# A change to a kernel

A Trainium2 kernel in raw Bass. Each change is traced through the code before it is run; then its result is given, and at the end why.

## The inputs

From the reference program:

~~~python
D_MODEL = 1024
BATCH = 1
SEQ = 256
DEPTH = 2
N_MIXERS = 2
N_HEADS = 16
HEAD_DIM = D_MODEL // N_HEADS
MOBA_BLOCK = 256
MOBA_TOPK = 3
Q_CHUNK = 32
ROPE_THETA = 10000.0
CONV_WIDTH = 3
D_FF = 2816
RMS_EPS = 1e-6
NEG_INF = -1e30
N_CONV_LAYERS = (DEPTH + 1) // 2
N_ATTN_LAYERS = DEPTH // 2
DEPTH_2 = 1
HEAD_DIM_2 = 64
Q_BLOCK = 128
EPS = 1e-6
NEG = -1e30
FORCE_SCORE = 1e4
SB_HEADS = 8
SB_W = SB_HEADS * HEAD_DIM_2
NSA_HEADS = 8
NSA_GROUPS = 2
NSA_HPG = NSA_HEADS // NSA_GROUPS
NSA_W = NSA_HEADS * HEAD_DIM_2
NSA_KV_W = NSA_GROUPS * HEAD_DIM_2
CMP_LEN = 32
CMP_STRIDE = 16
SEL_BLOCK = 64
SEL_TOPN = 4
WINDOW = 256
HGRN_HEADS = 4
HGRN_DK = 128
HGRN_DV = 128
HGRN_K_W = HGRN_HEADS * HGRN_DK
HGRN_V_W = HGRN_HEADS * HGRN_DV
HGRN_CHUNK = 64
N_BRANCH = 3
IN_SPLITS = (SB_W, SB_W, SB_W, NSA_W, 6 * NSA_KV_W, 3 * NSA_HEADS, HGRN_K_W, HGRN_K_W, HGRN_V_W, HGRN_V_W, N_BRANCH * D_MODEL)
IN_WIDTH = sum(IN_SPLITS)
PEER_HEADS = 8
PEER_NKEYS = 128
PEER_TOPK = 16
def setup_inputs(seed=0):
    out = dict(first_inputs(seed))
    for name, value in second_inputs(seed + 1).items():
        if name != "x":
            out[name + "_2"] = value
    return out
def setup_inputs(seed=0):
    import zlib
    import numpy as np
    out = dict(_drawn_inputs(seed))
    spreads = {}
    factors = {'ffn_norm': 3.174,
     'norm_mix_2': 6.92,
     'norm_ffn_2': 64.0,
     'nsa_cmp_pe_2': 31.928,
     'hgrn_norm_2': 24.224,
     'norm_final_2': 8.1}
    for name, (base, spread) in spreads.items():
        noise = np.random.default_rng([zlib.crc32(name.encode()), seed]).standard_normal(out[name].shape)
        drawn = base * np.exp(spread * noise) if base else spread * noise
        out[name] = jnp.asarray(drawn.astype(out[name].dtype))
    for name, factor in factors.items():
        out[name] = (out[name] * factor).astype(out[name].dtype)
    return out
~~~

## The kernel

This version passes the check below. Parts that the changes do not touch are left out, as marked.

~~~python
import numpy as np
import concourse.bass as bass
from concourse import mybir
F32 = mybir.dt.float32
F32R = mybir.dt.float32r
F16 = mybir.dt.float16
U32 = mybir.dt.uint32
ALU = mybir.AluOpType
ACT = mybir.ActivationFunctionType
AX = mybir.AxisListType
P = 128
T = 256
D = 1024
KD = D // P
FF = 2816
NF = FF // P
HD = 64
# ... lines 18 to 20 left out
RING = 3
LEVELS = [1 << l for l in range(8)]
NKEY = 128
TOPK = 16
PH = 8
# ... lines 26 to 35 left out
NPAR = _o
CPARTS = [("ident", P), ("iota", P), ("iota16", TOPK), ("swap", P), ("cos", T), ("sin", T),
          ("causal", SC3), ("strict", SC3), ("behind", P), ("cmpbias", 8 * 2 * CMP), ("pairs", (len(LEVELS) - 2) * P), ("rowok", 2)]
COFF = {}
_o = 0
for _n, _w in CPARTS:
    COFF[_n] = _o
    _o += _w
NCON = _o
class Step:
    def __init__(self, s, stride=0, i=None):
        self.s, self.stride, self.i = s, stride, i
    def lin(self, a, b=0):
        v = a * self.s + b
        return v if self.i is None else self.i * (a * self.stride) + v
    def mod(self, n, a=1, b=0):
        assert self.i is None or (a * self.stride) % n == 0
        return (a * self.s + b) % n
class Chain:
    def __init__(self, eng, sem):
        self.eng, self.sem, self.n, self.per, self.i = eng, sem, 0, 0, None
    def mark(self, ins):
        ins.then_inc(self.sem, 1)
        self.n += 1
        return self.n
# ... lines 61 to 63 left out
    def link(self, ins):
        self.mark(ins)
        self.need()
def steps(eng, chain, lo, hi, body, fn, first=0, per=0):
# ... lines 68 to 88 left out
    at, out = 0, {}
# ... lines 90 to 96 left out
CH = chunk_plan()
UP0, DOWN0 = CH["peer"], CH["peer"] + NKEY
# ... lines 99 to 105 left out
def build(nc, stream, xT, par, con, alibi_t, wg, wcmpk, wcmpv, peT, subk, fin2, y):
    def sem(name):
        return nc.alloc_semaphore(name)
    def sb(name, shape, dt=F32):
        return nc.alloc_sbuf_tensor(name, shape, dt)
    base = (nc.sbuf_base + 63) // 64 * 64
# ... lines 112 to 129 left out
        def take(self, *dims, parts=P, dt=F32):
            o = self.at
            size = int(np.prod(dims)) // (2 if dt == F16 else 1)
            self.at += (size + 7) // 8 * 8
            assert self.at <= self.end, (self.at, self.end)
            return at(o, *dims, parts=parts, dt=dt)
    l_ = Area(0)
    raw = l_.take(RING, D)
    w_hi, w_lo = l_.take(RING, D, dt=F32R), l_.take(RING, D, dt=F32R)
    x = l_.take(KD, T)
    O_HH = l_.at
# ... lines 141 to 147 stand in the diff
    cons = l_.take(NCON)
    A0 = l_.at
# ... lines 150 to 152 left out
    def par_(name, a, n=1):
        return tabs[:, bass.ds(a + POFF[name], n)]
    ident = con_("ident")
    ps = nc.alloc_psum_tensor("ps", [P, 8, 512], F32)
    acc = ps[:, 0:4, :]
    acc_tok = acc.rearrange("p (c h) f -> p c (h f)", c=2)
    f_ = Area(END - 8 * T)
    conv_g, conv_u, copied, rope_a, rope_b = f_.take(T), f_.take(T), f_.take(2, T), f_.take(T), f_.take(T)
    silu_o, z_f = f_.take(T), f_.take(T)
# ... lines 162 to 165 left out
    O_ATT = m_.at
# ... lines 167 to 173 left out
    O_OT = m_.at
# ... lines 175 to 178 left out
    wg_s = m_.take(KD, 24)
# ... lines 180 to 186 stand in the diff
    kc, vc = c_.take(2, CMP, parts=HD), c_.take(2, HD, parts=CMP)
# ... lines 188 to 197 left out
    part = at(O_ATT + 4 * T, 2, T)
    hq, hf, hg, hi = (hfeat[:, 4 * i:4 * i + 4, :] for i in range(4))
# ... lines 200 to 212 left out
    t_q, t_s = t_.take(PH, T), t_.take(32, NKEY)
# ... lines 214 to 229 left out
    ez = [(z_hi, z_lo), (at(O_NORM, T, dt=F32R), at(O_NORM + T, T, dt=F32R))]
    y_out = at(O_HH, 2, D)
    fin_row = at(O_HH + 2 * D, D)
    y_sum, y_mean, y_r = (at(O_HH + 3 * D + 8 * i, 2) for i in range(3))
    s_x = sem("x_loaded")
    s_par = sem("params_loaded")
    s_con = sem("constants_loaded")
    s_small = sem("gate_weights_loaded")
    s_cmp = sem("compression_loaded")
    s_keys = sem("sub_keys_loaded")
    keys_zeroed = sem("sub_keys_zeroed")
    ring_full = [sem(f"ring_full{r}") for r in range(RING)]
    chunk_done = sem("chunk_multiplied")
    pair_done = sem("last_down_pair_summed")
    s_ones = sem("ones_written")
    x_part = sem("x_part_updated")
    sq_part = sem("square_ready")
    sum_ready = sem("square_sum_ready")
    rms_ready = sem("rms_ready")
    h_tile = sem("h_tile_ready")
    h_part = sem("h_pair_split")
    hi_part = sem("h_pair_hi")
    x_normed = sem("x_normed")
# ... lines 253 to 258 stand in the diff
    tile_copied = sem("tile_copied")
    conv_g_done = sem("conv_g_done")
    conv_u_done = sem("conv_u_done")
    c_copied = sem("c_copied")
    silu_done = sem("silu_done")
    z_ready = sem("z_ready")
# ... lines 265 to 289 left out
    tk_pe, tk_act, tk_dve = sem("topk_tensor_stage"), sem("topk_scalar_stage"), sem("topk_vector_stage")
# ... lines 291 to 296 left out
    NCH = CH["end"]
# ... lines 298 to 300 left out
    TC = {"qkv": 0, "p_split": 24, "p_tok": 40, "p_feat": 46, "pq": 62}
    def bank(par, sub):
        return ps[:, 4 + 2 * par + sub // 2, (sub % 2) * T:(sub % 2) * T + T]
    def stream_all(sp):
        def one(st):
            r = st.mod(RING)
# ... lines 307 to 315 stand in the diff
        r = st.mod(RING, a, b)
        v = 16 * ((a * st.s + b) // RING + 1)
        act.wait_ge(ring_full[r], v if st.i is None else st.i * (16 * (a * st.stride // RING)) + v)
        nc.scalar.activation(w_hi[:, r, :], raw[:, r, :], ACT.Copy).then_inc(hi_done, 1)
# ... lines 320 to 322 left out
    def split_lo(dve, st, a, b):
        if st.i is None and a * st.s + b >= NCH:
            return
        r = st.mod(RING, a, b)
        dve.wait_ge(hi_done, st.lin(a, b + 1))
        nc.vector.tensor_tensor(w_lo[:, r, :], raw[:, r, :], w_hi[:, r, :].bitcast(F32), ALU.subtract)\
            .then_inc(lo_done[r], 1)
    def walk_act(act, st, a, b):
        act.wait_ge(chunk_done, st.lin(a, b + 1))
        split_hi(act, st, a, b + RING)
    def walk_dve(dve, st, a, b):
        split_lo(dve, st, a, b + RING)
    def range_act(act, lo, hi):
        steps(act, None, lo, hi, RING, lambda st: walk_act(act, st, 1, 0), first=lo + 1)
    def range_dve(dve, lo, hi):
        steps(dve, None, lo, hi, RING, lambda st: walk_dve(dve, st, 1, 0))
    def arrived(pe, st, a, b):
        r = st.mod(RING, a, b)
        pe.wait_ge(lo_done[r], lo_count(st, a, b))
        return r
    def exact(out, lhs, rhs, start, stop, **kw):
        nc.tensor.matmul(out, lhs[0], rhs[0], start=start, stop=False, **kw)
        nc.tensor.matmul(out, lhs[0], rhs[1], start=False, stop=False, **kw)
        return nc.tensor.matmul(out, lhs[1], rhs[0], start=False, stop=stop, **kw)
    def transposed(out, v, unit):
        return nc.tensor.transpose(out, v, unit)
    def wt(r, k):
        return w_hi[:, r, k * P:k * P + P], w_lo[:, r, k * P:k * P + P]
    def up(pe, slot, out, k0=0, nk=KD, rhs=(h_hi, h_lo), r0=0, inc=True, hwait=None):
        for k in range(nk):
            if hwait is not None and k % 2 == 0:
                pe.wait_ge(h_part, hwait + k // 2 + 1)
            ins = exact(out, wt(slot, k0 + k), (rhs[0][:, r0 + k, :], rhs[1][:, r0 + k, :]), k == 0, k == nk - 1)
        if inc:
            ins.then_inc(chunk_done, 1)
# ... lines 358 to 364 left out
    def up_at(name, per, j, u):
        return per, CH[name] + u - (1 if j > 0 else 0)
# ... lines 367 to 405 left out
                                               ALU.mult, ALU.mult).then_inc(y_normed, 1)
# ... lines 407 to 485 stand in the diff
        else:
            dve.wait_ge(chunk_done, last)
        nc.vector.tensor_tensor(x[:, 2 * k:2 * k + 2, :], x[:, 2 * k:2 * k + 2, :],
                                acc[:, k, :].rearrange("p (a t) -> p a t", a=2), ALU.add).then_inc(x_part, 1)
# ... lines 490 to 492 left out
    def split_pe(pe):
        g, c = TC["p_split"], CH["p_split"]
        def folded(v, b):
            for j in range(2):
                ins = nc.tensor.matmul(ps[:, b, 0:T], ones[:, 0:P], v[:, j, :], start=j == 0, stop=j == 1)
            ins.then_inc(sum_ready, 1)
        for n in range(16):
            pe.wait_ge(tile_copied, g + n - 1)
            r = arrived(pe, Step(n), 1, c)
# ... lines 502 to 509 stand in the diff
                folded(sq, 7)
# ... lines 511 to 513 left out
        gates_pe(pe)
# ... lines 515 to 526 stand in the diff
            split_hi(act, Step(n), 1, CH["p_split"] + RING)
            if n < 4:
# ... lines 529 to 561 stand in the diff
            walk(n)
# ... lines 563 to 570 left out
        dve.wait_ge(sum_ready, 6)
        nc.vector.tensor_tensor(conv_u, ps[:, 5, 0:T], conv_g, ALU.mult).then_inc(square_scaled, 1)
        walk(7)
        walk(8)
# ... lines 575 to 584 stand in the diff
            if k == 3:
                walk(9)
        walk(10)
        dve.wait_ge(h_tile, 2 * (HP[5] + 4))
# ... lines 589 to 594 left out
        def scale(i):
            dve.wait_ge(tile_copied, TC["p_split"] + 4 * i + 4)
            nc.vector.tensor_tensor(heads[:, 8 * i:8 * i + 8, :], heads[:, 8 * i:8 * i + 8, :],
                                    both[0:HD].unsqueeze(1).broadcast_to([HD, 8, T]), ALU.mult).then_inc(heads_scaled, 1)
# ... lines 599 to 605 stand in the diff
        scale(2)
        walk_dve(dve, Step(0), 1, CH["p_tok"])
        scale(3)
    def split_z(dve, dc, st, name, per, n, last=False):
# ... lines 610 to 617 left out
    def conv(dve, dc, dst, src, wname, tap0):
        yield nc.vector.tensor_scalar(dst, src, par_(wname, tap0 + 2), None, ALU.mult)
        yield nc.vector.scalar_tensor_tensor(dst[:, 1:T], src[:, 0:T - 1], par_(wname, tap0 + 1), dst[:, 1:T],
                                             ALU.mult, ALU.add)
        yield nc.vector.scalar_tensor_tensor(dst[:, 2:T], src[:, 0:T - 2], par_(wname, tap0), dst[:, 2:T],
                                             ALU.mult, ALU.add)
    def ffn_dve(dve, dc, name, wname, sems0):
        n = NF
        def one(st, last=False):
# ... lines 627 to 630 left out
            dve.wait_ge(chunk_done, st.lin(a, b + 1))
# ... lines 632 to 639 stand in the diff
# ... lines 640 to 642 left out
            next(cg).then_inc(conv_g_done, 1)
# ... lines 644 to 653 left out
        def one(st):
            for u in range(2):
                walk_act(act, st, *up_at(name, 3, st.s, u))
            act.wait_ge(conv_g_done, st.lin(1, sems0 + 1))
            nc.scalar.activation(silu_o, conv_g, ACT.Silu).then_inc(silu_done, 1)
            if st.s >= 1:
                walk_act(act, st, *down_at(name, 3, NF, st.s))
        steps(act, None, 0, NF, 2, one, first=2)
    def sc_dve(dve, dc):
        def one(st, last=False):
            par = st.mod(2)
            for u in range(3):
# ... lines 666 to 679 stand in the diff
    def sc_act(act):
        def one(st):
            for u in range(2):
                walk_act(act, st, *up_at("sc", 4, st.s, u))
            if st.s >= 1:
                act.wait_ge(z_ready, st.lin(1))
            nc.scalar.activation(silu_o, bank(st.mod(2), 1), ACT.Copy).then_inc(c_copied, 1)
            walk_act(act, st, *up_at("sc", 4, st.s, 2))
# ... lines 688 to 700 stand in the diff
            pe.wait_ge(tile_copied, g - 1 + i if i < 2 else g - 2 + 2 * i)
            if i == 0 and hwait is not None:
                pe.wait_ge(h_part, hwait + 4)
            for u in range(2):
                r = arrived(pe, Step(skip + 2 * i + u), 1, CH[name])
                for c in range(2):
                    for k in range(4):
                        hk = tuple(h[:, 4 * u + k, c * P:c * P + P] for h in (h_hi, h_lo))
                        wk = tuple(w[:, r, k * T:k * T + T] for w in (w_hi, w_lo))
# ... lines 710 to 736 stand in the diff
# ... lines 737 to 740 left out
# ... lines 741 to 751 stand in the diff
            if st.s >= 2:
                act.wait_ge(rope_done, st.lin(1, -1))
# ... lines 754 to 759 stand in the diff
# ... lines 760 to 762 left out
            dc.mark(nc.vector.tensor_tensor(rope_a, copied[:, st.mod(2), :], con_("cos"), ALU.mult))
# ... lines 764 to 767 left out
        steps(dve, dc, 0, 16, 6, one, first=4, per=2)
    def heads_pool(pool, base, n, q):
        def one(st):
            if base + st.s >= 2:
                pool.wait_ge(s_ready, st.lin(1, base - 1))
            nc.gpsimd.tensor_copy(a_q[:, st.mod(2), :], q(st)).then_inc(q_staged, 1)
        steps(pool, None, 0, n, 2, one, first=2)
    def prev(st, n=1):
        return Step(st.s - n, st.stride, st.i)
    def head_stages_pe(pe, base, k, v, q=None):
# ... lines 778 to 805 left out
    def heads_pe(pe, base, n, k, v, q=None, beside=None):
        scores, turn, values = head_stages_pe(pe, base, k, v, q)
        def one(st):
            if st.s < n:
                scores(st)
            if beside is not None and st.s < n:
                beside(pe, st.s)
            if 2 <= st.s <= n + 1:
                turn(prev(st, 2))
            if st.s >= 3:
                values(prev(st, 3))
        steps(pe, None, 0, n, 2, one, first=n if q else 4)
# ... lines 818 to 824 left out
    def soft_act(act, base, n, loop=True, beside=None):
# ... lines 826 to 840 left out
        steps(act, None, 0, n, 2, one, first=2 if loop else n)
        one(Step(n))
        one(Step(n + 1))
    def soft_dve(dve, dc, base, n, bias, out, loop=True, beside=None):
# ... lines 845 to 859 left out
        def one(st):
            if st.s < n:
                score(st)
            if st.s >= 3:
                rows(prev(st, 3))
            if beside is not None:
                beside(dve, st.s)
        steps(dve, dc, 0, n, 2, one, first=4 if loop else n, per=1)
# ... lines 868 to 873 left out
    def gate_pe(pe, g, lo=0, hi=KD):
# ... lines 875 to 999 left out
    def head_cols(st, o=0):
        return otok[:, :, bass.ds(st.lin(HD, o), HD)]
    def rows_soft(st, o):
        dst = head_cols(st)
# ... lines 1004 to 1016 left out
    def turn_out_dve(dve, base):
        for g in range(4):
            dve.wait_ge(ot_copied, base + g + 1)
            nc.vector.tensor_tensor(oT_lo[:, 2 * g:2 * g + 2, :], ps[:, 4 + g, :].rearrange("p (a t) -> p a t", a=2),
                                    oT_hi[:, 2 * g:2 * g + 2, :].bitcast(F32), ALU.subtract).then_inc(ot_split, 1)
    def wo_pe(pe):
        for j in range(KD):
            pe.wait_ge(ot_split, j // 2 + 1)
# ... lines 1025 to 1031 stand in the diff
                                       start=(k == 0), stop=(k == KD - 1))
# ... lines 1033 to 1054 left out
        for dst, hd in ((blk_k, 24), (blk_v, 26)):
# ... lines 1056 to 1147 left out
        ac.link(nc.scalar.activation(h_tmp, h_tmp, ACT.Exp, scale=-1.0))
# ... lines 1149 to 1153 left out
        nc.scalar.activation(h_tmp, h_tmp, ACT.Ln, bias=1.0).then_inc(hg_act_s, 1)
# ... lines 1155 to 1207 left out
        nc.scalar.activation(h_tmp, h_tmp, ACT.Exp, scale=-0.5).then_inc(hg_act_s, 1)
# ... lines 1209 to 1367 left out
    def merged_dve(dve, dc, j):
        hi_, lo_ = ez[j % 2]
# ... lines 1370 to 1384 left out
    def peer_turn_pe(pe):
        pe.wait_ge(tk_dve, 2)
        for i in range(3):
            for c in range(2):
                ins = transposed(ps[:, i, c * P:c * P + P], t_key[:, i, c, :], ident)
# ... lines 1390 to 1395 stand in the diff
                ins = nc.tensor.matmul(ps[:, 4 * c + a // 2, (a % 2) * T:(a % 2) * T + T], t_q[:, a, c * P:c * P + P],
# ... lines 1397 to 1399 left out
    def peer_top_act(act):
# ... lines 1401 to 1407 stand in the diff
            for at0 in (0, 8):
# ... lines 1409 to 1496 left out
        ins.then_inc(gm_done, 1)
# ... lines 1498 to 1504 stand in the diff
        if n == 0:
# ... lines 1506 to 1515 left out
        steps(pe, None, 0, NB, 6, second, first=2)
# ... lines 1517 to 1520 left out
        steps(pe, None, 0, NB, 6, third, first=2)
# ... lines 1522 to 1524 left out
        def one(st):
            act.wait_ge(chunk_done, st.lin(1, UP0 + 1))
            nc.scalar.activation(emap[:, st.lin(1), :], ps[:, 4 + st.mod(2), 0:T], ACT.Gelu).then_inc(gelu_done, 1)
            split_hi(act, st, 1, UP0 + RING)
# ... lines 1529 to 1537 left out
        def z(st, gates=None):
# ... lines 1539 to 1546 left out
        steps(act, None, 1, HALF, 6, z, first=2)
# ... lines 1548 to 1551 left out
    def peer_dve(dve, dc):
# ... lines 1553 to 1568 left out
        steps(dve, dc, 0, NB, 6, second, first=1, per=2)
# ... lines 1570 to 1577 left out
        def third(st, last=False):
# ... lines 1579 to 1590 left out
        def fourth(st):
            z_rest(st, 1, 0)
            walk_dve(dve, st, 1, DOWN0 - 2)
# ... lines 1594 to 1605 stand in the diff
                    sp.wait_ge(y_normed, 2 * c + h + 1)
                    sp.dma_start(y[:, c, h * 512:h * 512 + 512], y_out[:, c, h * 512:h * 512 + 512]).then_inc(s_y, 16)
            sp.wait_ge(s_y, 16 * 4)
        @block.gpsimd
        def _(pool):
# ... lines 1611 to 1626 left out
            pool.wait_ge(chunk_done, DOWN0)
            pool.dma_start(fin_row, fin2).then_inc(s_fin, 16)
        @block.tensor
# ... lines 1630 to 1640 stand in the diff
            keep_clock_pe(4, 2)
            pe.wait_ge(tile_copied, 24)
            heads_pe(pe, HB["moba"], 16, lambda st: heads[:, st.lin(1, 16), :],
                     lambda st, c: vtok[:, c, bass.ds(st.lin(HD), HD)], beside=clock_beside_pe)
# ... lines 1645 to 1652 stand in the diff
            pe.wait_ge(cmp_dve_s, 5)
            pe.wait_ge(tile_copied, TC["p_feat"] + 16)
# ... lines 1655 to 1662 left out
# ... lines 1663 to 1686 stand in the diff
            cmp_act(act, ac)
            stick_act(act, ac, HB["sb"], 8)
            soft_act(act, HB["nsa"], 16, loop=False, beside=gates_beside_act)
# ... lines 1690 to 1728 stand in the diff
            for n in (1, 2):
# ... lines 1730 to 1737 left out
                     loop=False, beside=gates_beside_dve)
# ... lines 1739 to 1751 stand in the diff
    c = np.zeros((P, NCON), np.float32)
# ... lines 1753 to 1832 left out
    stream = np.empty((len(s), P, D), np.float32)
    for i, c in enumerate(s):
        stream[i] = c
    par = np.zeros((P, NPAR), np.float32)
# ... lines 1837 to 1863 left out
def kernel(**inputs):
# ... lines 1865 to 1867 left out
    arrays, args = {}, []
    for name, a in lay_out(inputs).items():
        a = np.ascontiguousarray(a)
        arrays[name] = a
        args.append(nc.dram_tensor(name, a.shape, F32, kind="ExternalInput").ap())
# ... lines 1873 to 1876 left out
~~~

## The check

Each version is built for the chip and then run in the instruction-level simulator with its race detector on. The run must end, and the outputs must be finite and agree with the reference within bounds. A version can fail by a data race, a semaphore race, a deadlock, NaN or inf, wrong values, a read of memory that it has not written, or a refusal by the build. The simulator fills memory that was never written with NaN and refuses most reads of bytes that still belong to an earlier tile.

## Change 1, to the kernel above

~~~diff
--- before.py
+++ after.py
@@ -141,7 +141,7 @@
     h_hi, h_lo = l_.take(KD, T, dt=F32R), l_.take(KD, T, dt=F32R)
     z_hi, z_lo = l_.take(T, dt=F32R), l_.take(T, dt=F32R)
     tabs = l_.take(NPAR)
-    ones, eps, g_both = l_.take(T), l_.take(1), l_.take(KD)
+    ones, eps, g_both, r_tok = l_.take(T), l_.take(1), l_.take(KD), l_.take(2)
     O_NORM = l_.at
     norm_t, rstd = l_.take(T), l_.take(T)
     O_CONS = l_.at
@@ -180,7 +180,11 @@
     SCR = m_.at
     sq, h_f = at(O_HF, KD, T), at(O_HF + KD * T, KD, T)
     sq2 = h_f
-    wide_hi, wide_lo = at(O_OT, KD, T, dt=F32R), at(O_OT + KD * T, KD, T, dt=F32R)
+    wide = {i: (h_hi, h_lo) for i in range(4)}
+    wide[4] = at(O_OT, KD, T, dt=F32R), at(O_OT + KD * T, KD, T, dt=F32R)
+    wide[5] = at(A0, KD, T, dt=F32R), at(A0 + KD * T, KD, T, dt=F32R)
+    gain = {i: par_(name, 0, KD) for i, name in enumerate(("mix0", "ffn0", "mix1", "ffn1", "", "ffn2")) if name}
+    gain[4] = g_both
     c_ = Area(O_OT, O_HF)
     wk_s, wv_s = c_.take(16, HD), c_.take(16, HD)
     pe_s = c_.take(32, parts=HD)
@@ -253,6 +257,8 @@
     wide_high, wide_split = sem("unnormed_high"), sem("unnormed_pair_split")
     sq2_part, sq_folded, square_scaled = sem("weighted_square_ready"), sem("squares_folded"), sem("second_sum_scaled")
     heads_scaled = sem("heads_scaled")
+    up_scaled, rope_scaled = sem("up_pair_scaled"), sem("rope_tables_scaled")
+    r_ready, rtok_made, rtok_copied = sem("factor_row_ready"), sem("factor_turned"), sem("factor_turned_copied")
     hi_done = sem("chunk_hi_ready")
     lo_done = [sem(f"chunk_lo_ready{r}") for r in range(RING)]
     z_full = sem("z_full_ready")
@@ -307,9 +313,9 @@
             if st.s >= RING:
                 sp.wait_ge(lo_done[r], lo_count(st, 1, 0) - 1)
             sp.dma_start(raw[:, r, :], stream[st.lin(1), :, :]).then_inc(ring_full[r], 16)
-            if st.s == RING - 1:
+            if st.s == 4 * RING - 1:
                 sp.dma_start(cons[:, :], con).then_inc(s_con, 16)
-        steps(sp, None, 0, NCH, RING, one, first=RING)
+        steps(sp, None, 1, NCH, RING, one, first=4 * RING)
     def split_hi(act, st, a, b):
         if st.i is None and a * st.s + b >= NCH:
             return
@@ -407,79 +413,127 @@
     def keep_clock_pe(n, b, cols=T):
         for _ in range(n):
             nc.tensor.matmul(ps[:, b, 0:cols], ones[:, 0:P], ones[:, 0:cols], start=True, stop=True)
-    def norm_pe(pe, parts):
+    def sums_pe(pe, i, k):
+        pe.wait_ge(sq_part, 4 * i + k + 1)
+        for j in (2 * k, 2 * k + 1):
+            ins = nc.tensor.matmul(ps[:, 7, 0:T], ones[:, 0:P], sq[:, j, :], start=(j == 0), stop=(j == 7))
+        if k == 3:
+            ins.then_inc(sum_ready, 1)
+    def first_pe(pe, i, slot, out, beside=True):
+        hi_, lo_ = wide[i]
         for k in range(4):
-            pe.wait_ge(sq_part, parts + k + 1)
+            if beside:
+                sums_pe(pe, i, k)
+            pe.wait_ge(wide_split, 4 * i + k + 1)
             for j in (2 * k, 2 * k + 1):
-                ins = nc.tensor.matmul(ps[:, 7, 0:T], ones[:, 0:P], sq[:, j, :], start=(j == 0), stop=(j == 7))
-        ins.then_inc(sum_ready, 1)
-        keep_clock_pe(12, 5)
-    def gated_pe(pe, name, n, ups, body, free, free_base, hb):
+                ins = exact(out, wt(slot, j), (hi_[:, j, :], lo_[:, j, :]), j == 0, j == KD - 1)
+        ins.then_inc(chunk_done, 1)
+    def r_tok_pe(pe, n):
+        pe.wait_ge(r_ready, n)
+        for c in range(2):
+            ins = nc.tensor.matmul(ps[:, 3, c:c + 1], rstd[:, c * P:c * P + P], ident[:, 0:1], start=c == 0, stop=c == 1,
+                                   skip_group_check=True)
+        ins.then_inc(rtok_made, 1)
+    def r_tok_act(act, n):
+        act.wait_ge(rtok_made, n)
+        nc.scalar.activation(r_tok[:, :], ps[:, 3, 0:2], ACT.Copy).then_inc(rtok_copied, 1)
+        act.wait_ge(rtok_copied, n)
+    def gated_pe(pe, name, n, ups, body, free, free_base, i):
         def one(st):
             if st.s < n:
                 if st.s >= 2:
                     pe.wait_ge(free, st.lin(1, free_base - 1))
                 for u in range(ups):
-                    up(pe, arrived(pe, st, *up_at(name, ups + 1, st.s, u)), bank(st.mod(2), u),
-                       hwait=hb if st.s == 0 and u == 0 else None)
+                    slot = arrived(pe, st, *up_at(name, ups + 1, st.s, u))
+                    if st.s == 0 and u == 0:
+                        first_pe(pe, i, slot, bank(0, 0), beside=i > 0)
+                        continue
+                    if st.s == 1 and u == 2:
+                        pe.wait_ge(rms_ready, 1)
+                    up(pe, slot, bank(st.mod(2), u))
+                    if i == 0 and st.s == 0 and u == 1:
+                        for k in range(4):
+                            sums_pe(pe, 0, k)
             if st.s >= 1:
                 pe.wait_ge(z_ready, st.lin(1, ZB[name]))
                 r = arrived(pe, st, *down_at(name, ups + 1, n, st.s))
                 down(pe, r, (z_hi, z_lo), st.s == 1, st.s == n)
         steps(pe, None, 0, n, body, one, first=2)
         one(Step(n))
-    def residual_dve(dve, dc, stage, last):
-        for k in range(4):
-            if k < 3:
-                dve.wait_ge(pair_done, 3 * stage + k + 1)
-            else:
-                dve.wait_ge(chunk_done, last)
-            nc.vector.tensor_tensor(x[:, 2 * k:2 * k + 2, :], x[:, 2 * k:2 * k + 2, :],
-                                    acc[:, k, :].rearrange("p (a t) -> p a t", a=2), ALU.add).then_inc(x_part, 1)
-    def norm_act(act, n, source, base, hb=None, counts="part", first_chunks=0, last=None):
-        for k in range(4):
-            act.wait_ge(source, base + {"x": 0, "part": k + 1, "tile": 2 * k + 2}[counts])
-            nc.scalar.activation(sq[:, 2 * k:2 * k + 2, :], x[:, 2 * k:2 * k + 2, :], ACT.Square).then_inc(sq_part, 1)
-        for c in range(first_chunks):
-            split_hi(act, Step(c), 1, 0)
+    def wide_hi_act(act, w, k):
+        for j in (2 * k, 2 * k + 1):
+            nc.scalar.activation(wide[w][0][:, j, :], x[:, j, :], ACT.Copy, scale=gain[w][:, j:j + 1]).then_inc(wide_high, 1)
+    def wide_lo_dve(dve, w, k):
+        hi_, lo_ = wide[w]
+        dve.wait_ge(wide_high, 8 * w + 2 * k + 2)
+        for j in (2 * k, 2 * k + 1):
+            ins = nc.vector.scalar_tensor_tensor(lo_[:, j, :], x[:, j, :], gain[w][:, j:j + 1],
+                                                 hi_[:, j, :].bitcast(F32), ALU.mult, ALU.subtract)
+        ins.then_inc(wide_split, 1)
+    def square_act(act, k):
+        nc.scalar.activation(sq[:, 2 * k:2 * k + 2, :], x[:, 2 * k:2 * k + 2, :], ACT.Square).then_inc(sq_part, 1)
+    def root_act(act, n):
         act.wait_ge(sum_ready, n + 1)
         nc.scalar.activation(norm_t[:, :], ps[:, 7, 0:T], ACT.Sqrt, bias=eps[:, 0:1], scale=1.0 / D).then_inc(rms_ready, 1)
-        if last is not None:
-            walk_act(act, Step(last - 1), 1, 0)
-        if hb is not None:
-            for k in range(4):
-                act.wait_ge(h_tile, 2 * (hb + k + 1))
-                nc.scalar.activation(h_hi[:, 2 * k:2 * k + 2, :], h_f[:, 2 * k:2 * k + 2, :], ACT.Copy)\
-                    .then_inc(hi_part, 1)
-    def norm_dve(dve, dc, n, weight, hb=None):
+    def joint_act(act, i, n, last):
+        for k in range(4):
+            act.wait_ge(x_part, 4 * (i - 1) + k + 1)
+            wide_hi_act(act, i, k)
+            square_act(act, k)
+        walk_act(act, Step(last - 1), 1, 0)
+        root_act(act, n)
+    def joint_dve(dve, i, last):
+        walk_dve(dve, Step(last - 3), 1, 0)
+        residual_add_dve(dve, i - 1, last, 0)
+        residual_add_dve(dve, i - 1, last, 1)
+        wide_lo_dve(dve, i, 0)
+        residual_add_dve(dve, i - 1, last, 2)
+        wide_lo_dve(dve, i, 1)
+        residual_add_dve(dve, i - 1, last, 3)
+        wide_lo_dve(dve, i, 2)
+        wide_lo_dve(dve, i, 3)
+        walk_dve(dve, Step(last - 2), 1, 0)
+        walk_dve(dve, Step(last - 1), 1, 0)
+    def recip_dve(dve, dc, n):
         dve.wait_ge(rms_ready, n + 1)
         dc.link(nc.vector.reciprocal(rstd[:, :], norm_t[:, :]))
-        dst = x if hb is None else h_f
-        if hb:
-            dve.wait_ge(h_part, hb)
-        def low(k):
-            dve.wait_ge(hi_part, hb + k + 1)
-            nc.vector.tensor_tensor(h_lo[:, 2 * k:2 * k + 2, :], h_f[:, 2 * k:2 * k + 2, :],
-                                    h_hi[:, 2 * k:2 * k + 2, :].bitcast(F32), ALU.subtract).then_inc(h_part, 1)
-        for k in range(KD):
-            ins = nc.vector.scalar_tensor_tensor(dst[:, k, :], x[:, k, :], par_(weight, k), rstd[:, :],
-                                                 ALU.mult, ALU.mult)
-            ins.then_inc(h_tile if hb is not None else x_normed, 1)
-            if hb is not None and k % 2 and k >= 3:
-                low((k - 3) // 2)
-        if hb is None:
-            dve.wait_ge(x_normed, KD)
-            return
-        low(3)
-        dve.wait_ge(h_part, hb + 4)
-    def wide_hi_act(act, i, g):
-        nc.scalar.activation(wide_hi[:, i, :], x[:, i, :], ACT.Copy, scale=g[:, i:i + 1]).then_inc(wide_high, 1)
-    def wide_lo_dve(dve, k, g):
-        dve.wait_ge(wide_high, 2 * k + 2)
-        for i in (2 * k, 2 * k + 1):
-            ins = nc.vector.scalar_tensor_tensor(wide_lo[:, i, :], x[:, i, :], g[:, i:i + 1],
-                                                 wide_hi[:, i, :].bitcast(F32), ALU.mult, ALU.subtract)
-        ins.then_inc(wide_split, 1)
+    def high_act(act, hb):
+        for k in range(4):
+            act.wait_ge(h_tile, 2 * (hb + k + 1))
+            nc.scalar.activation(h_hi[:, 2 * k:2 * k + 2, :], h_f[:, 2 * k:2 * k + 2, :], ACT.Copy).then_inc(hi_part, 1)
+    def low_dve(dve, hb, k):
+        dve.wait_ge(hi_part, hb + k + 1)
+        nc.vector.tensor_tensor(h_lo[:, 2 * k:2 * k + 2, :], h_f[:, 2 * k:2 * k + 2, :],
+                                h_hi[:, 2 * k:2 * k + 2, :].bitcast(F32), ALU.subtract).then_inc(h_part, 1)
+    def start_act(act):
+        split_hi(act, Step(0), 1, 0)
+        act.wait_ge(s_par, 16)
+        for k in range(4):
+            act.wait_ge(s_x, 16 * (k // 2 + 1))
+            wide_hi_act(act, 0, k)
+        split_hi(act, Step(1), 1, 0)
+        for k in range(4):
+            square_act(act, k)
+        split_hi(act, Step(2), 1, 0)
+        root_act(act, 0)
+    def start_dve(dve, dc):
+        split_lo(dve, Step(0), 1, 0)
+        dve.wait_ge(s_par, 16)
+        for k in range(4):
+            dve.wait_ge(s_x, 16 * (k // 2 + 1))
+            wide_lo_dve(dve, 0, k)
+        split_lo(dve, Step(1), 1, 0)
+        split_lo(dve, Step(2), 1, 0)
+        recip_dve(dve, dc, 0)
+        dc.link(nc.vector.tensor_tensor(rope_a, rstd, rstd, ALU.mult))
+    def turn_tables_dve(dve, dc):
+        recip_dve(dve, dc, 2)
+        dve.wait_ge(s_con, 16)
+        o = COFF["cos"]
+        both = cons[:, o:o + 2 * T].rearrange("p (a t) -> p a t", a=2)
+        nc.vector.tensor_tensor(both, both, rstd[:, :].unsqueeze(1).broadcast_to([P, 2, T]), ALU.mult)\
+            .then_inc(rope_scaled, 1)
+        dve.wait_ge(rope_scaled, 1)
     def residual_add_dve(dve, stage, last, k):
         if k < 3:
             dve.wait_ge(pair_done, 3 * stage + k + 1)
@@ -502,8 +556,8 @@
             out = bank(n % 2, 0)
             for k in range(KD):
                 if n == 0 and k % 2 == 0:
-                    pe.wait_ge(wide_split, k // 2 + 1)
-                ins = exact(out, wt(r, k), (wide_hi[:, k, :], wide_lo[:, k, :]), k == 0, k == KD - 1)
+                    pe.wait_ge(wide_split, 16 + k // 2 + 1)
+                ins = exact(out, wt(r, k), (wide[4][0][:, k, :], wide[4][1][:, k, :]), k == 0, k == KD - 1)
             ins.then_inc(chunk_done, 1)
             if n == 3:
                 pe.wait_ge(sq_folded, 1)
@@ -515,12 +569,11 @@
     def split_act(act):
         for k in range(4):
             act.wait_ge(x_part, 12 + k + 1)
-            wide_hi_act(act, 2 * k, g_both)
-            wide_hi_act(act, 2 * k + 1, g_both)
+            wide_hi_act(act, 4, k)
             if k == 2:
                 walk_act(act, Step(CH["p_split"] - 1), 1, 0)
         for k in range(4):
-            nc.scalar.activation(sq[:, 2 * k:2 * k + 2, :], x[:, 2 * k:2 * k + 2, :], ACT.Square).then_inc(sq_part, 1)
+            square_act(act, k)
         for n in range(16):
             act.wait_ge(chunk_done, CH["p_split"] + n + 1)
             copy_heads(act, None, Step(n), TC["p_split"], heads).then_inc(tile_copied, 1)
@@ -529,33 +582,19 @@
                 for i in (2 * n, 2 * n + 1):
                     nc.scalar.activation(sq2[:, i, :], x[:, i, :], ACT.Square, scale=par_("fin1", i)).then_inc(sq2_part, 1)
             if n == 4:
-                act.wait_ge(sum_ready, 5)
-                nc.scalar.activation(norm_t, ps[:, 7, 0:T], ACT.Sqrt, bias=eps[:, 0:1], scale=1.0 / D).then_inc(rms_ready, 1)
+                root_act(act, 4)
             if n == 8:
                 act.wait_ge(square_scaled, 1)
                 nc.scalar.activation(norm_t, conv_u, ACT.Sqrt, bias=eps[:, 0:1], scale=1.0 / D).then_inc(rms_ready, 1)
             if n == 13:
-                for k in range(4):
-                    act.wait_ge(h_tile, 2 * (HP[5] + k + 1))
-                    nc.scalar.activation(h_hi[:, 2 * k:2 * k + 2, :], h_f[:, 2 * k:2 * k + 2, :], ACT.Copy)\
-                        .then_inc(hi_part, 1)
+                high_act(act, HP[5])
         gates_act(act)
     def split_dve(dve, dc):
         last = CH["p_split"]
         r4, r5, both = rstd, rope_a, rope_b
         def walk(n):
             walk_dve(dve, Step(last + n), 1, 0)
-        walk(-3)
-        residual_add_dve(dve, 3, last, 0)
-        residual_add_dve(dve, 3, last, 1)
-        wide_lo_dve(dve, 0, g_both)
-        residual_add_dve(dve, 3, last, 2)
-        wide_lo_dve(dve, 1, g_both)
-        residual_add_dve(dve, 3, last, 3)
-        wide_lo_dve(dve, 2, g_both)
-        wide_lo_dve(dve, 3, g_both)
-        walk(-2)
-        walk(-1)
+        joint_dve(dve, 4, last)
         dve.wait_ge(sq_part, 20)
         fold_dve(dc, sq)
         for n in range(4):
@@ -575,10 +614,6 @@
         dve.wait_ge(rms_ready, 6)
         dc.link(nc.vector.reciprocal(r5, norm_t[:, :]))
         dc.link(nc.vector.tensor_tensor(both, r5, r4, ALU.mult))
-        def low(k):
-            dve.wait_ge(hi_part, HP[5] + k + 1)
-            nc.vector.tensor_tensor(h_lo[:, 2 * k:2 * k + 2, :], h_f[:, 2 * k:2 * k + 2, :],
-                                    h_hi[:, 2 * k:2 * k + 2, :].bitcast(F32), ALU.subtract).then_inc(h_part, 1)
         for k in range(KD):
             nc.vector.scalar_tensor_tensor(h_f[:, k, :], x[:, k, :], g_both[:, k:k + 1], both, ALU.mult, ALU.mult)\
                 .then_inc(h_tile, 1)
@@ -599,7 +634,7 @@
         scale(0)
         walk(13)
         for k in range(4):
-            low(k)
+            low_dve(dve, HP[5], k)
         walk(14)
         scale(1)
         walk(15)
@@ -632,8 +667,11 @@
             if st.s >= 1:
                 dve.wait_ge(z_ready, st.lin(1, ZB[name]))
             par = st.mod(2)
-            cg = conv(dve, dc, conv_g, bank(par, 0), wname, st.lin(3, 0))
-            cu = conv(dve, dc, conv_u, bank(par, 1), wname, st.lin(3, NF * 3))
+            nc.vector.tensor_tensor(copied, ps[:, 4 + 2 * par, :].rearrange("p (a t) -> p a t", a=2),
+                                    rstd[:, :].unsqueeze(1).broadcast_to([P, 2, T]), ALU.mult).then_inc(up_scaled, 1)
+            dve.wait_ge(up_scaled, st.lin(1, sems0 + 1))
+            cg = conv(dve, dc, conv_g, copied[:, 0, :], wname, st.lin(3, 0))
+            cu = conv(dve, dc, conv_u, copied[:, 1, :], wname, st.lin(3, NF * 3))
             g1, u1 = dc.mark(next(cg)), dc.mark(next(cu))
             dc.need(g1)
             g2 = dc.mark(next(cg))
@@ -666,14 +704,17 @@
                 a, b = up_at("sc", 4, st.s, u)
                 if not last or u < 2:
                     walk_dve(dve, st, a, b)
+                if u == 1:
+                    dve.wait_ge(c_copied, st.lin(1, 1))
+                    if st.s >= 1:
+                        dve.wait_ge(z_ready, st.lin(1))
+                    dc.mark(nc.vector.tensor_tensor(rope_b, silu_o, rope_a, ALU.mult))
+                    dc.link(nc.vector.tensor_tensor(copied[:, 0, :], bank(par, 0), rstd[:, :], ALU.mult))
             dve.wait_ge(chunk_done, st.lin(a, b + 1))
-            dve.wait_ge(c_copied, st.lin(1, 1))
-            if st.s >= 1:
-                dve.wait_ge(z_ready, st.lin(1))
-            dc.link(nc.vector.tensor_tensor(conv_u, silu_o, bank(par, 2), ALU.mult))
+            dc.link(nc.vector.tensor_tensor(conv_u, rope_b, bank(par, 2), ALU.mult))
             for ins in conv(dve, dc, conv_g, conv_u, "sconv", st.lin(3)):
                 dc.link(ins)
-            nc.vector.tensor_tensor(z_f, conv_g, bank(par, 0), ALU.mult).then_inc(z_full, 1)
+            nc.vector.tensor_tensor(z_f, conv_g, copied[:, 0, :], ALU.mult).then_inc(z_full, 1)
             split_z(dve, dc, st, "sc", 4, KD, last)
         steps(dve, dc, 0, KD - 1, 6, one)
         one(Step(KD - 1), last=True)
@@ -688,13 +729,17 @@
             if st.s >= 1:
                 walk_act(act, st, *down_at("sc", 4, KD, st.s))
         steps(act, None, 0, KD, 6, one)
-    def project_pe(pe, name, n, hb=None):
-        def one(st):
-            g = TC[name]
-            if g + st.s >= 2:
-                pe.wait_ge(tile_copied, st.lin(1, g - 1))
-            up(pe, arrived(pe, st, 1, CH[name]), bank(st.mod(2, 1, g), 0), hwait=hb if st.s == 0 else None)
-        steps(pe, None, 0, n, 6, one, first=1 if hb is not None else 0)
+    def query_pe(pe):
+        g = TC["pq"]
+        for n in range(KD):
+            pe.wait_ge(tile_copied, g + n - 1)
+            r = arrived(pe, Step(n), 1, CH["pq"])
+            if n == 0:
+                first_pe(pe, 5, r, bank(0, 0))
+            else:
+                up(pe, r, bank(n % 2, 0), rhs=wide[5])
+            if n == 3:
+                r_tok_pe(pe, 2)
     def tokens_pe(pe, name, n, skip=0, hwait=None):
         g = TC[name] + skip
         for i in range(n // 2):
@@ -710,27 +755,46 @@
                         ins = exact(ps[:, 4 + 2 * (i % 2), c * T:c * T + T], hk, wk, u == 0 and c == 0 and k == 0,
                                     u == 1 and k == 3, skip_group_check=True)
                 ins.then_inc(chunk_done, 1)
-    def tokens_act(act, name, n, skip=0):
+    def tokens_act(act, name, n, skip=0, scale=lambda c: 1.0):
         for i in range(n // 2):
             for u in range(2):
                 act.wait_ge(chunk_done, CH[name] + skip + 2 * i + u + 1)
                 if u == 1:
                     for c in range(2):
                         nc.scalar.activation(vtok[:, c, i * T:i * T + T], ps[:, 4 + 2 * (i % 2), c * T:c * T + T],
-                                             ACT.Copy).then_inc(tile_copied, 1)
+                                             ACT.Copy, scale=scale(c)).then_inc(tile_copied, 1)
                 split_hi(act, Step(skip + 2 * i + u), 1, CH[name] + RING)
     def copy_heads(act, ac, st, g, dst):
         src = bank(st.mod(2, 1, g), 0)
         nc.scalar.activation(dst[:, st.lin(2), :], src[0:HD, :], ACT.Copy)
         return nc.scalar.activation(dst[:, st.lin(2, 1), :], src[HD:P, :], ACT.Copy)
-    def copy_feat(act, ac, st, g, dst):
-        return nc.scalar.activation(dst[:, st.lin(1), :], bank(st.mod(2, 1, g), 0), ACT.Copy)
-    def project_act(act, ac, name, n, copy, *args):
-        def one(st):
-            act.wait_ge(chunk_done, st.lin(1, CH[name] + 1))
-            copy(act, ac, st, TC[name], *args).then_inc(tile_copied, 1)
-            split_hi(act, st, 1, CH[name] + RING)
-        steps(act, None, 0, n, 6, one)
+    def query_act(act):
+        for n in range(KD):
+            act.wait_ge(chunk_done, CH["pq"] + n + 1)
+            nc.scalar.activation(t_q[:, n, :], bank(n % 2, 0), ACT.Copy).then_inc(tile_copied, 1)
+            split_hi(act, Step(n), 1, CH["pq"] + RING)
+            if n == 2:
+                high_act(act, HP[6])
+            if n == 4:
+                r_tok_act(act, 2)
+    def query_dve(dve, dc):
+        def normed(lo, hi):
+            for k in range(lo, hi):
+                nc.vector.scalar_tensor_tensor(h_f[:, k, :], x[:, k, :], par_("ffn2", k), rstd[:, :],
+                                               ALU.mult, ALU.mult).then_inc(h_tile, 1)
+        dve.wait_ge(rms_ready, 7)
+        nc.vector.reciprocal(rstd[:, :], norm_t[:, :]).then_inc(r_ready, 1)
+        dve.wait_ge(r_ready, 2)
+        walk_dve(dve, Step(CH["pq"]), 1, 0)
+        normed(0, 4)
+        walk_dve(dve, Step(CH["pq"] + 1), 1, 0)
+        normed(4, 8)
+        dve.wait_ge(h_tile, 2 * (HP[6] + 4))
+        for n in range(2, 6):
+            walk_dve(dve, Step(CH["pq"] + n), 1, 0)
+            low_dve(dve, HP[6], n - 2)
+        for n in range(6, KD):
+            walk_dve(dve, Step(CH["pq"] + n), 1, 0)
     def qk_pe(pe):
         def swap(st):
             pe.wait_ge(tile_copied, st.lin(1))
@@ -741,11 +805,18 @@
         def one(st):
             if st.s >= 2:
                 pe.wait_ge(tile_copied, st.lin(1, -1))
-            up(pe, arrived(pe, st, 1, CH["qkv"]), bank(st.mod(2), 0), hwait=8 if st.s == 0 else None)
+            slot = arrived(pe, st, 1, CH["qkv"])
+            if st.s == 0:
+                first_pe(pe, 2, slot, bank(0, 0))
+            else:
+                up(pe, slot, bank(st.mod(2), 0))
+            if st.s == 1:
+                pe.wait_ge(rms_ready, 3)
             if st.s >= 1:
                 swap(st)
         steps(pe, None, 0, 16, 6, one, first=4)
         swap(Step(16))
+        r_tok_pe(pe, 1)
     def qk_act(act):
         def one(st):
             act.wait_ge(chunk_done, st.lin(1, CH["qkv"] + 1))
@@ -754,6 +825,7 @@
             nc.scalar.activation(copied[:, st.mod(2), :], bank(st.mod(2), 0), ACT.Copy).then_inc(tile_copied, 1)
             split_hi(act, st, 1, CH["qkv"] + RING)
         steps(act, None, 0, 16, 6, one, first=4)
+        r_tok_act(act, 1)
     def qk_dve(dve, dc):
         def one(st):
             walk_dve(dve, st, 1, CH["qkv"])
@@ -1025,7 +1097,7 @@
             down(pe, arrived(pe, Step(j), 1, CH["wo"]), (oT_hi[:, j, :], oT_lo[:, j, :]), j == 0, j == KD - 1)
     def gates_pe(pe):
         pe.wait_ge(s_small, 16 * 1)
-        pe.wait_ge(h_tile, 2 * 20)
+        pe.wait_ge(h_tile, 2 * (HP[5] + 4))
         for c in range(2):
             for k in range(KD):
                 ins = nc.tensor.matmul(ps[:, 0, c * 24:c * 24 + 24], h_f[:, k, c * P:c * P + P], wg_s[:, k, :],
@@ -1390,6 +1462,7 @@
         ins.then_inc(tk_pe, 1)
     def peer_scores_pe(pe):
         pe.wait_ge(tile_copied, TC["pq"] + KD)
+        pe.wait_ge(rtok_copied, 2)
         pe.wait_ge(s_keys, 32)
         for c in range(2):
             for a in range(PH):
@@ -1401,7 +1474,7 @@
         for b in range(8):
             act.wait_ge(tk_pe, b + 1)
             nc.scalar.activation(t_s[:, 4 * b:4 * b + 4, :], ps[:, b, :].rearrange("p (r k) -> p r k", r=4),
-                                 ACT.Copy).then_inc(tk_act, 1)
+                                 ACT.Copy, scale=r_tok[:, b // 4:b // 4 + 1]).then_inc(tk_act, 1)
     def top16(dc, rows, src, best, where, us):
         for lo in range(0, rows, 8):
             rs = range(lo, min(lo + 8, rows))
@@ -1498,7 +1571,8 @@
     def expert_up_pe(pe, st, a, b):
         if a * st.s + b >= 2:
             pe.wait_ge(gelu_done, st.lin(a, b - 1))
-        up(pe, arrived(pe, st, a, b + UP0), ps[:, 4 + st.mod(2, a, b), 0:T])
+        up(pe, arrived(pe, st, a, b + UP0), ps[:, 4 + st.mod(2, a, b), 0:T],
+           hwait=HP[6] if a * st.s + b == 0 else None)
     def expert_down_pe(pe, st, a, b):
         pe.wait_ge(z_ready, st.lin(a, b + ZB["peer"] + 1))
         n = a * st.s + b
@@ -1594,12 +1668,14 @@
         steps(dve, None, HALF, NKEY - RING, 6, fourth)
         for n in range(NKEY - RING, NKEY):
             fourth(Step(n))
-    HP = {0: 0, 1: 4, 2: 8, 3: 12, 5: 16, 6: 20}
+    HP = {5: 0, 6: 4}
     with nc.Block() as block:
         @block.sync
         def _(sp):
-            sp.dma_start(x[:, :, :], xT).then_inc(s_x, 16)
             sp.dma_start(tabs[:, :], par).then_inc(s_par, 16)
+            sp.dma_start(raw[:, 0, :], stream[0, :, :]).then_inc(ring_full[0], 16)
+            for h in range(2):
+                sp.dma_start(x[:, 4 * h:4 * h + 4, :], xT[:, 4 * h:4 * h + 4, :]).then_inc(s_x, 16)
             stream_all(sp)
             for c in range(2):
                 for h in range(2):
@@ -1630,11 +1706,8 @@
         def _(pe):
             pe.wait_ge(s_ones, 2)
             keep_clock_pe(8, 5)
-            norm_pe(pe, 0)
-            gated_pe(pe, "sc", KD, 3, 6, z_full, 0, HP[0])
-            norm_pe(pe, 4)
-            gated_pe(pe, "ffn0", NF, 2, 2, conv_u_done, 0, HP[1])
-            norm_pe(pe, 8)
+            gated_pe(pe, "sc", KD, 3, 6, z_full, 0, 0)
+            gated_pe(pe, "ffn0", NF, 2, 2, up_scaled, 0, 1)
             pe.wait_ge(s_con, 16)
             qk_pe(pe)
             tokens_pe(pe, "qkv", 8, skip=16)
@@ -1645,8 +1718,7 @@
             pe.wait_ge(o_read, 16)
             turn_out_pe(pe, 0)
             wo_pe(pe)
-            norm_pe(pe, 12)
-            gated_pe(pe, "ffn1", NF, 2, 2, conv_u_done, NF, HP[3])
+            gated_pe(pe, "ffn1", NF, 2, 2, up_scaled, NF, 3)
             split_pe(pe)
             tokens_pe(pe, "p_tok", 6, hwait=HP[5])
             cmp_pe(pe)
@@ -1663,24 +1735,23 @@
             gate_pe(pe, 13)
             hg_pe(pe)
             merge_pe(pe)
-            norm_pe(pe, 20)
-            project_pe(pe, "pq", KD, hb=HP[6])
+            query_pe(pe)
             peer_scores_pe(pe)
             peer_pe(pe)
         @block.scalar
         def _(act):
             ac = Chain(act, act_c)
-            norm_act(act, 0, s_x, 16, HP[0], "x", first_chunks=RING)
+            start_act(act)
             sc_act(act)
-            norm_act(act, 1, x_part, 0, HP[1], last=CH["ffn0"])
+            joint_act(act, 1, 1, CH["ffn0"])
             ffn_act(act, "ffn0", 0)
-            norm_act(act, 2, x_part, 4, HP[2], last=CH["qkv"])
+            joint_act(act, 2, 2, CH["qkv"])
             qk_act(act)
-            tokens_act(act, "qkv", 8, skip=16)
+            tokens_act(act, "qkv", 8, skip=16, scale=lambda c: r_tok[:, c:c + 1])
             soft_act(act, HB["moba"], 16)
             turn_out_act(act, 0)
             range_act(act, CH["wo"], CH["ffn1"] - 1)
-            norm_act(act, 3, x_part, 8, HP[3], last=CH["ffn1"])
+            joint_act(act, 3, 3, CH["ffn1"])
             ffn_act(act, "ffn1", NF)
             split_act(act)
             tokens_act(act, "p_tok", 6)
@@ -1690,39 +1761,28 @@
             turn_out_act(act, 4)
             hg_act(act)
             merge_act(act)
-            norm_act(act, 6, x_part, 16, HP[6], last=CH["pq"])
-            project_act(act, ac, "pq", KD, copy_feat, t_q)
+            joint_act(act, 5, 6, CH["pq"])
+            query_act(act)
             peer_top_act(act)
             peer_act(act)
             final_act(act)
         @block.vector
         def _(dve):
             dc = Chain(dve, dve_c)
-            for c in range(RING):
-                split_lo(dve, Step(c), 1, 0)
-            dve.wait_ge(s_par, 16)
-            norm_dve(dve, dc, 0, "mix0", HP[0])
+            start_dve(dve, dc)
             sc_dve(dve, dc)
-            residual_dve(dve, dc, 0, CH["ffn0"])
-            for c in (3, 2):
-                walk_dve(dve, Step(CH["ffn0"] - c), 1, 0)
-            norm_dve(dve, dc, 1, "ffn0", HP[1])
-            walk_dve(dve, Step(CH["ffn0"] - 1), 1, 0)
+            joint_dve(dve, 1, CH["ffn0"])
+            recip_dve(dve, dc, 1)
             ffn_dve(dve, dc, "ffn0", "fconv0", 0)
-            residual_dve(dve, dc, 1, CH["qkv"])
-            for c in (3, 2):
-                walk_dve(dve, Step(CH["qkv"] - c), 1, 0)
-            norm_dve(dve, dc, 2, "mix1", HP[2])
-            walk_dve(dve, Step(CH["qkv"] - 1), 1, 0)
-            dve.wait_ge(s_con, 16)
+            joint_dve(dve, 2, CH["qkv"])
+            turn_tables_dve(dve, dc)
             qk_dve(dve, dc)
             range_dve(dve, CH["qkv"] + 16, CH["wo"])
             soft_dve(dve, dc, HB["moba"], 16, lambda st: con_("causal"), rows_soft, loop=False)
             turn_out_dve(dve, 0)
-            range_dve(dve, CH["wo"], CH["ffn1"] - 1)
-            residual_dve(dve, dc, 2, CH["ffn1"])
-            norm_dve(dve, dc, 3, "ffn1", HP[3])
-            walk_dve(dve, Step(CH["ffn1"] - 1), 1, 0)
+            range_dve(dve, CH["wo"], CH["ffn1"] - 3)
+            joint_dve(dve, 3, CH["ffn1"])
+            recip_dve(dve, dc, 3)
             dc.link(nc.vector.tensor_tensor(g_both, par_("fin1", 0, KD), par_("mix2", 0, KD), ALU.mult))
             ffn_dve(dve, dc, "ffn1", "fconv1", NF)
             split_dve(dve, dc)
@@ -1739,13 +1799,8 @@
             turn_out_dve(dve, 4)
             hg_dve(dve, dc)
             merge_dve(dve, dc)
-            residual_dve(dve, dc, 4, CH["pq"])
-            for c in (3, 2):
-                walk_dve(dve, Step(CH["pq"] - c), 1, 0)
-            norm_dve(dve, dc, 6, "ffn2", HP[6])
-            walk_dve(dve, Step(CH["pq"] - 1), 1, 0)
-            range_dve(dve, CH["pq"], UP0 - RING)
-            range_dve(dve, UP0 - RING, UP0)
+            joint_dve(dve, 5, CH["pq"])
+            query_dve(dve, dc)
             peer_dve(dve, dc)
             final_dve(dve)
 def constants():
~~~

### Trace

1. Hunks in order, no judgement.
- `r_tok = l_.take(2)`: 8 more words, so `O_NORM`, `O_CONS` and `A0` move 32 bytes.
- `wide`: entries 0-3 are `h_hi, h_lo`, entry 4 is at `O_OT`, entry 5 at `A0`; `gain` is the matching table.
- New semaphores: `up_scaled`, `rope_scaled`, `r_ready`, `rtok_made`, `rtok_copied`.
- The stream loop starts at 1; the constants load moves to step 11.
- The norm helpers become `sums_pe`, `first_pe`, `joint_*`, `start_*`, `recip_dve`, `turn_tables_dve`; PSUM bank 7 holds the sums and bank 3 the turned factor.
- `split_*` uses wide index 4, with `wide_split` offset 16.
- The ffn scales the up banks into `copied`; `sc_dve` scales by `rope_a` and `rstd`.
- `query_*` replaces `project_*`; `tokens_act` and `peer_top_act` take a scale from `r_tok`.
- `expert_up_pe` gains `hwait=HP[6]`; `HP` becomes `{5: 0, 6: 4}`.
- `x` is loaded by two DMAs on `s_x`; chunk 0 is loaded ahead of them. The engine blocks call the new helpers.

2. Space. `r_tok` costs 8 words per partition. The total cannot be formed from the printed lines, and `take` asserts against the end of its area. The growth is small.

3. Stream. `raw[:, 0, :]` is loaded by hand with `ring_full[0]` += 16, and `steps(sp, None, 1, NCH, ...)` supplies the rest. Chunk 3 is the second load of slot 0, reaching 32; `split_hi` for chunk 3 waits for 16 * (3//3 + 1) = 32. The counts agree. Step 11 = 4 * RING - 1 lies inside the first 12 steps, so `s_con` is raised once.

4. Start on `s_x`. `for h in range(2)` issues two loads, each adding 16, with no wait between them. ACT and DVE wait for `16 * (k // 2 + 1)`, so k = 0 waits for 16 while the second load may be in flight. Can increments of load 1 satisfy the wait meant for load 0? The Trainium skill's DMA page says each load's semaphore climbs as separate engines finish, and that two loads in flight on one semaphore can pass the first's count early. It also says completion is not FIFO per issuing engine. Nothing printed closes this: it is a possible early read of `x[:, 0:4, :]`. Whether the simulator raises increments piecemeal for these two loads is not shown.

5. First norm, i = 0. ACT makes eight `wide_high`; `wide_lo_dve` waits for 2, 4, 6, 8 and gives `wide_split` 1 to 4. `first_pe(..., beside=False)` waits for 1 to 4 and writes bank 4. After u = 1, `sums_pe` waits for `sq_part` 1 to 4, writes bank 7 and raises `sum_ready` to 1. `root_act(act, 0)` reads bank 7 and raises `rms_ready` to 1. Does an up matmul reach bank 7 too early? `bank(1, 2)` is 4 + 2 + 1 = 7, first written at s = 1, u = 2, and `pe.wait_ge(rms_ready, 1)` stands before it. Closed.

6. Chunks during the start. ACT splits 0, 1, 2 before the root; chunk 1 needs no norm, so PE can run u = 1 and then the sums. DVE splits 0, makes the four low parts, splits 1 and 2, then waits for `rms_ready` 1. No cycle appears here.

7. Later counts. For i = 1, 2, 3, `sq_part` waits run 5-8, 9-12, 13-16 and `wide_split` matches them. Split reaches `sq_part` 20 and `wide_split` 17-20, agreeing with `16 + k // 2 + 1`. The two folds give `sum_ready` 5 and 6. For i = 5, `sq_part` is 21-24 and `sum_ready` 7; `joint_act(act, 5, 6, ...)` waits for 7 and `query_dve` for `rms_ready` 7. All agree.

8. Ffn. `copied` is `[P, 2, T]`, and the input view of bank 4 + 2 * par has the same shape; the other input is `rstd` in SBUF, so there is one PSUM operand. `up_scaled` reaches s + 1 + sems0, and DVE waits for exactly that before reading `copied`. PE at step s needs s - 1, which covers the bank used two steps ago. Closed for the printed part.

9. `sc_dve`. `rope_b` is made after `c_copied` s + 1, then `copied[:, 0, :]` is linked. The last product reads that copy. `rope_a` is written by `start_dve` through `dc.link`. The writers precede the readers.

10. qkv. `joint_dve(dve, 2, ...)` and `joint_act(act, 2, 2, ...)` raise `rms_ready` to 3. `turn_tables_dve` calls `recip_dve(dve, dc, 2)`, waits for `s_con` 16, and scales cos and sin in place with `rope_scaled` 1. PE waits for `rms_ready` 3 before the first swap. Then `qk_pe` ends with `r_tok_pe(pe, 1)`.

11. Who satisfies `pe.wait_ge(r_ready, n)` with n = 1? `recip_dve` uses `dc.link(nc.vector.reciprocal(...))`; `link` calls `mark`, which does `ins.then_inc(self.sem, 1)`, and that chain's semaphore is not `r_ready`. The scaling instruction increments `rope_scaled`. The name `r_ready` is new in this diff, so the unchanged left-out lines cannot name it. Its only increment is in `query_dve`: `nc.vector.reciprocal(rstd[:, :], norm_t[:, :]).then_inc(r_ready, 1)`.

12. Can that increment arrive while PE waits? `query_dve` runs after `joint_dve(dve, 5, CH["pq"])`, whose residual needs `pair_done` and `chunk_done` values from the merge matmuls. Its own `rms_ready` 7 also needs PE's seventh sum. On PE all of these stand after `r_tok_pe(pe, 1)`. So PE waits for ever at `r_ready` 0. ACT finishes the sixteen qk steps and stops in `r_tok_act(act, 1)` at `rtok_made` 1. DVE stops for want of the next chunks from ACT or PE.

13. The count confirms it: even if reached, `query_dve` increments once and then does `dve.wait_ge(r_ready, 2)`, which would expect an earlier increment that the code lacks.

14. Remaining places. `wide[5]` at `A0` is read by `query_pe` while `query_act` writes `t_q` and `query_dve` writes `h_f`; the start of `t_` is left out, so overlap cannot be settled. `peer_scores_pe` waits for `rtok_copied` 2, which protects bank 3 from its writes. The `r_tok[:, b // 4:b // 4 + 1]` scale is a per-partition SBUF operand and is legal for ACT.

15. Ranking. The split `x` load in step 4 is met earliest but depends on how two loads' increments interleave. The missing increment of step 11 stops every schedule after the qk tiles. The forecast is a hang on `r_ready`, with a semaphore race on `s_x` as the main alternative.

Verdict before the run: it deadlocks (chance of passing: 3 in 100).

### Result

The version failed with a semaphore race.

~~~text
SemaphoreRace: Activation (I-7273) waits for semaphore $100 x_loaded >= 16, which can be met by SP (I-154) (incremented it to 16) and also by SP (I-155) (incremented it to 32): on hardware the wait may pass after either.
~~~

## Trying a fix

Step 4 found this: `x_loaded` >= 16 is the wait for `x`'s first half, and SP's I-154 and I-155 are its two unordered loads, raising it to 16 and 32. Each half needs its own semaphore. Step 11's missing first `r_ready` increment needs supplying in `turn_tables_dve` too.

~~~diff
--- before.py
+++ after.py
@@ -237,4 +237,5 @@
     y_sum, y_mean, y_r = (at(O_HH + 3 * D + 8 * i, 2) for i in range(3))
     s_x = sem("x_loaded")
+    x_halves = [s_x, sem("x_rest_loaded")]
     s_par = sem("params_loaded")
     s_con = sem("constants_loaded")
@@ -510,5 +511,5 @@
         act.wait_ge(s_par, 16)
         for k in range(4):
-            act.wait_ge(s_x, 16 * (k // 2 + 1))
+            act.wait_ge(x_halves[k // 2], 16)
             wide_hi_act(act, 0, k)
         split_hi(act, Step(1), 1, 0)
@@ -521,5 +522,5 @@
         dve.wait_ge(s_par, 16)
         for k in range(4):
-            dve.wait_ge(s_x, 16 * (k // 2 + 1))
+            dve.wait_ge(x_halves[k // 2], 16)
             wide_lo_dve(dve, 0, k)
         split_lo(dve, Step(1), 1, 0)
@@ -528,5 +529,7 @@
         dc.link(nc.vector.tensor_tensor(rope_a, rstd, rstd, ALU.mult))
     def turn_tables_dve(dve, dc):
-        recip_dve(dve, dc, 2)
+        dve.wait_ge(rms_ready, 3)
+        nc.vector.reciprocal(rstd[:, :], norm_t[:, :]).then_inc(r_ready, 1)
+        dve.wait_ge(r_ready, 1)
         dve.wait_ge(s_con, 16)
         o = COFF["cos"]
@@ -1676,5 +1679,5 @@
             sp.dma_start(raw[:, 0, :], stream[0, :, :]).then_inc(ring_full[0], 16)
             for h in range(2):
-                sp.dma_start(x[:, 4 * h:4 * h + 4, :], xT[:, 4 * h:4 * h + 4, :]).then_inc(s_x, 16)
+                sp.dma_start(x[:, 4 * h:4 * h + 4, :], xT[:, 4 * h:4 * h + 4, :]).then_inc(x_halves[h], 16)
             stream_all(sp)
             for c in range(2):
~~~

Each half of `x` now has one load and one full count of 16, so neither wait can be met by the other load. `r_ready` reaches 1 in `turn_tables_dve` and 2 in `query_dve`, matching both PE waits and both DVE waits. One more semaphore is taken. The main risk is a fault hidden by the first: the areas at `A0`, where `wide[5]` may meet `t_q` or merge buffers, rest on left-out lines. Chance of passing: 73 in 100.

The patched version passed the check.

The run confirms that the two repairs pass together; neither was tested alone, and the patched version was not run on a chip. The patch cures the race: each half of `x` has its own count, and both loads may still be in flight together. It gives up no part of the change, at the price of one semaphore. The forecast's worry about areas at `A0` rested on left-out lines, and the check reported no fault there.

## Why change 1 failed

The rule that decides the case is on the DMA page of the Trainium skill: increments of two DMAs in flight on one semaphore can fill the first one's count before its data has all landed, so a load that is waited for alone while another is in flight needs its own. A chip would be exposed too: `wide_hi_act(act, 0, 0)` could read tiles of `x` that have not landed. Before the change a single DMA filled all of `x`, so 16 could only mean that load.

The trace in hindsight. Step 4 had the cause and the right page rule, but called it "a possible early read" and said that piecemeal increments were "not shown". Step 15 then ranked it below `r_ready` because it "depends on how two loads' increments interleave". The check lists a semaphore race as a failure, and two unordered increments of 16 against a wait for 16 are one, without any early landing having to be seen. The wait stands in `start_act`, before the qk work, so it is met first.

Steps 11 to 13 found a real second fault by reading. The failing version raises `r_ready` only in `query_dve`, after PE's wait for 1; the patched version also raises it in `turn_tables_dve`. The hang itself was not run, since both faults were mended in one try.

Step 6 found no cycle, which holds, but did not return to the `s_x` waits in the same functions.

To carry over. When several DMAs, such as the parts of a split load, raise one semaphore, a wait for less than their full sum is safe only if each increment that it does not count is ordered after the wait or after the increments that it does count. Otherwise treat it as a semaphore race, and rank it by where the wait stands, not by whether data would land early.
